# A change to a kernel

A Trainium2 kernel in Tile. Each change is traced through the code before it is run; then its result is given, and at the end why.

## The inputs

From the reference program:

~~~python
D_MODEL = 1024
BATCH = 1
SEQ = 256
DEPTH = 2
HEAD_DIM = 64
MIX_WIDTH = D_MODEL
N_MIXERS = 4
GROUP_WIDTH = MIX_WIDTH // N_MIXERS
DIL_HEADS = GROUP_WIDTH // HEAD_DIM
DIL_PATTERNS = ((128, 1), (512, 4), (2048, 16))
DIL_MAX_WIN = 2048
Q_BLOCK = 128
NSA_HEADS = GROUP_WIDTH // HEAD_DIM
NSA_CMP_LEN = 32
NSA_CMP_STRIDE = 16
NSA_CMP_HIDDEN = 256
NSA_SEL_LEN = 64
NSA_TOPN = 16
NSA_WIN = 512
NSA_BRANCHES = 3
FORCE_BONUS = 1.0e4
GLA_HEADS = 4
GLA_DV = GROUP_WIDTH // GLA_HEADS
GLA_DK = GLA_DV // 2
GLA_RANK = 16
GLA_TAU = 16.0
GLA_CHUNK = 16
S5_GROUP = 16
S5_GROUPS = GROUP_WIDTH // S5_GROUP
S5_STATE = 64
D_FF = 2752
N_EXPERTS = 8
TOP_K = 2
D_FF_EXPERT = 3584
N_SOFTMAX_HEADS = DIL_HEADS + NSA_HEADS
EPS = 1e-6
NEG_INF = -1e30
PROJ_WIDTH = sum(w for _, w in PROJ_LAYOUT)
kernel_name = "hybrid_parallel_mixer_block"
~~~

The reference program's inputs, by name, type and shape:

~~~text
x: float32 [1, 256, 1024]
norm1_g: float32 [2, 1024]
w_in: float32 [2, 1024, 2460]
dil_qk_g: float32 [2, 2, 64]
nsa_qk_g: float32 [2, 4, 64]
nsa_cmp_pos: float32 [2, 2, 32, 64]
nsa_cmp_w1: float32 [2, 2, 2048, 256]
nsa_cmp_w2: float32 [2, 2, 256, 64]
gla_wa2: float32 [2, 16, 128]
gla_ba: float32 [2, 128]
gla_norm_g: float32 [2, 64]
s5_a_re: float32 [2, 16, 64]
s5_a_im: float32 [2, 16, 64]
s5_b_re: float32 [2, 16, 64, 16]
s5_b_im: float32 [2, 16, 64, 16]
s5_c_re: float32 [2, 16, 16, 64]
s5_c_im: float32 [2, 16, 16, 64]
s5_d: float32 [2, 256]
s5_log_dt: float32 [2, 16]
s5_glu_w: float32 [2, 256, 256]
s5_glu_b: float32 [2, 256]
out_norm_g: float32 [2, 1024]
w_out: float32 [2, 1024, 1024]
norm2_g: float32 [2, 1024]
ffn_w_gate: float32 [1, 1024, 2752]
ffn_w_up: float32 [1, 1024, 2752]
ffn_w_down: float32 [1, 2752, 1024]
moe_router_w: float32 [1, 1024, 8]
moe_router_b: float32 [1, 8]
moe_w_gate: float32 [1, 8, 1024, 3584]
moe_w_up: float32 [1, 8, 1024, 3584]
moe_w_down: float32 [1, 8, 3584, 1024]
~~~

## The kernel

This version passes the check below. Parts that the changes do not touch are left out, as marked.

~~~python
import math
from contextlib import ExitStack
import numpy as np
import concourse.bass as bass
import concourse.tile as tile
from concourse import mybir
F32 = mybir.dt.float32
F32R = mybir.dt.float32r
I32 = mybir.dt.int32
AF = mybir.ActivationFunctionType
ALU = mybir.AluOpType
AX = mybir.AxisListType
E = mybir.EngineType
P = 128
D = 1024
# ... lines 16 to 20 left out
NE = 8
# ... lines 22 to 35 left out
TWO_PI = 2.0 * math.pi
PI_A = 6.28125
PI_B = 0.0019350051879882812
# ... lines 39 to 42 left out
PI_C = TWO_PI - PI_A - PI_B
# ... lines 44 to 47 left out
               ("gla_k", 128), ("gla_v", 256), ("gla_a", 16), ("gla_r", 256), ("s5_u", 256)):
    OFF[_n] = (_o, _w)
    _o += _w
PAR = {}
_o = 0
for _n, _w in (("on", 8), ("dqg", 1), ("dkg", 2), ("nqg", 1), ("kcg", 2), ("ksw", 1),
               ("pos", 32), ("w2k", 256), ("w2v", 128), ("wa2", 128), ("gng", 64), ("s5d", 2),
               ("gw", 512), ("gb", 2), ("br", 256), ("bi", 256), ("cr", 256), ("ci", 256)):
    PAR[_n] = (_o, _w)
    _o += _w
PARW = _o
CST = {}
_o = 0
for _n, _w in (("id", 128), ("o256", 128), ("b64", 128), ("sl", 32), ("hm", 4), ("h2", 2), ("du", 256)):
# ... lines 62 to 69 stand in the diff
CAW = 2304
def _constants():
    c = np.zeros((P, CSTW), np.float32)
    def put(n, v):
        o, w = CST[n]
        c[:, o:o + w] = np.asarray(v, np.float32).reshape(P, w)
    p = np.arange(P)
    put("id", np.eye(P))
    put("o256", np.full((P, P), 1.0 / 256))
    put("b64", (p[:, None] // 64 == p[None, :] // 64) / 64.0)
    put("hm", p[:, None] // 32 == np.arange(4)[None, :])
    put("sl", (p[:, None] % 32 == np.arange(32)[None, :] % 16) & (np.arange(32)[None, :] % 16 < 15)
        & (p[:, None] // 64 == np.arange(32)[None, :] // 16))
    put("h2", p[:, None] // 64 == np.arange(2)[None, :])
    put("du", np.concatenate([p[:, None] == (p % 64 + 64 * i)[None, :] for i in range(2)], 1))
    e = np.arange(8)
    cm = np.zeros((P, CMW), np.float32)
# ... lines 87 to 92 stand in the diff
    t, tp = p[:, None], p[None, :]
    for l in range(7):
        w = 1 << l
        mid = tp // (2 * w) * (2 * w) + w
        sec = tp % (2 * w) >= w
        M[:, l] = np.where(sec, (mid <= t) & (t <= tp), (tp < t) & (t < mid))
        i2 = np.arange(64)[None, :]
        i = i2 // w * 2 * w + w + i2 % w
        mk[:, l] = (t // (2 * w) == i // (2 * w)) & (t % (2 * w) < w)
    M[:, 8] = M[:, 6]
    M[:, 7] = t > tp
    M[:, 9] = t <= tp
    g[:, :1280] = M.reshape(P, -1)
    g[:, 1280:] = mk.reshape(P, -1)
    a = np.zeros((P, CAW), np.float32)
    d = 128 + p[:, None] - np.arange(256)[None, :]
    mult = (d <= 128).astype(np.float64) + (d % 4 == 0) + (d % 16 == 0)
    ok = (d >= 0) & (mult > 0)
    lnm = np.log(np.where(ok, mult, 1.0))
# ... lines 112 to 115 left out
    sl = (2.0 ** (-2.0 * np.arange(4) - 1))[None, None, :, None]
    dist = tt - (cc * 16 + 31)
    val = (dist >= 0) & (cc < 15) & (sl > 0)
    a[:, 0:1024] = bd.reshape(P, -1)
    a[:, 1024:2048] = bn.reshape(P, -1)
    a[:, 2048:2176] = np.where(val, -sl * dist, NEGB).reshape(P, -1)
    a[:, 2176:2304] = val.reshape(P, -1)
    return c, g, a, cm
def _layout(inp):
# ... lines 125 to 127 left out
    r["cst"], r["cg"], r["ca"], r["cm"] = _constants()
    L = NL
    par = np.zeros((L, P, PARW), np.float32)
    def put(n, l, v, rows=slice(None)):
# ... lines 132 to 135 left out
    for l in range(L):
# ... lines 137 to 148 left out
        put("pos", l, f["nsa_cmp_pos"][l].reshape(2, 16, P).transpose(2, 0, 1))
# ... lines 150 to 152 left out
        put("wa2", l, f["gla_wa2"][l], slice(0, 16))
        put("wa2", l, f["gla_ba"][l][None], slice(64, 65))
# ... lines 155 to 176 left out
    def cols(l, *names):
        out = []
        for n in names:
            if isinstance(n, int):
                out.append(np.zeros((D, n), np.float32))
            else:
                o, w = OFF[n]
                out.append(f["w_in"][l][:, o:o + w])
# ... lines 185 to 208 left out
    for g in range(FFG):
        a, b = 256 * g, min(256 * g + 256, D_FF)
        for i, k in enumerate(("ffn_w_gate", "ffn_w_up")):
# ... lines 212 to 220 left out
    moe = np.empty((NE, 7, 6, P, 2048), np.float32)
    for i, k in enumerate(("moe_w_gate", "moe_w_up")):
        w = f[k][0].reshape(NE, 2, 4, P, 7, 512)
        moe[:, :, 2 * i:2 * i + 2] = w.transpose(0, 4, 1, 3, 2, 5).reshape(NE, 7, 2, P, 2048)
    w = f["moe_w_down"][0].reshape(NE, 7, 2, 2, P, D)
    moe[:, :, 4:6] = w.transpose(0, 1, 2, 4, 3, 5).reshape(NE, 7, 2, P, 2048)
    r["moe"] = moe
# ... lines 228 to 230 left out
class Build:
# ... lines 232 to 239 left out
    def mm(self, out, lhsT, rhs, start, stop):
        self.nc.tensor.matmul(out, lhsT, rhs, start=start, stop=stop, skip_group_check=True)
    def weights(self, cx, name, ring, hl, keep=0):
        self.ring, self.nhl, self.iraw, self.ihl, self.keep = ring, hl, 0, 0, keep
        if ring.strip("w"):
            self.wx = cx.enter_context(self.tc.tile_pool(name=name, bufs=1, side="right", reuse_waits="tile"))
    def load(self, src, cuts=1, halves=2):
        ring = self.ring
        c = ring[self.iraw % len(ring)]
        t = (self.wp if c == "w" else self.wx).tile([P, 2048], F32, name="raw", tag="raw" + c, bufs=ring.count(c))
        for c in range(cuts):
            s = slice(2048 // cuts * c, 2048 // cuts * (c + 1))
            s = slice(s.start, min(s.stop, 1024 * halves))
            i = self.nc.sync.dma_start(t[:, s], src[:, s])
            if self.iraw < self.keep:
                self.tc.keep_in_program_order(i)
        self.iraw += 1
        return [t[:, 1024 * i:1024 * i + 1024] for i in range(halves)]
    def split(self, raw, g=None, tail=None, start=1, key=None, place=None):
        out = []
        for j, r in enumerate(raw):
            eng = g[j] if type(g) is tuple else g
            if key is not None and LO[self.l][2 * key + j] == "g":
                eng = self.nc.gpsimd
            if place and j == 0:
                hi, lo = place
                r = r.rearrange("p (a b) -> p a b", a=8)
            else:
                i = self.ihl % (HL + self.nhl)
                self.ihl += 1
                pool, n = (self.wx, self.nhl) if i < self.nhl else (self.wp, HL)
                hi = pool.tile([P, 1024], F32R, name="whi", tag="whi", bufs=n)
                lo = pool.tile([P, 1024], F32R, name="wlo", tag="wlo", bufs=n)
            self.last_hi = self.nc.scalar.activation(hi, r, AF.Copy).ins
            def sub(lo=lo, r=r, hi=hi, eng=eng or self.nc.vector):
                self.last_lo = eng.tensor_sub(lo, r, hi.bitcast(F32)).ins
            if tail is not None and j >= start:
                tail.append(sub)
            else:
                sub()
            out.append((hi, lo))
        return out
# ... lines 282 to 289 left out
    def rsqrt(self, pool, out, in_, scale, tag):
        nc = self.nc
        nc.scalar.activation(out, in_, AF.Ln, bias=self.eps, scale=scale)
        nc.scalar.activation(out, out, AF.Exp, scale=-0.5)
    def run(self):
        tc, nc, a = self.tc, self.nc, self.a
        with ExitStack() as ctx:
            self.cp = ctx.enter_context(tc.tile_pool(name="cp", bufs=1))
# ... lines 298 to 303 left out
            self.wp = ctx.enter_context(tc.tile_pool(name="wp", bufs=1, reuse_waits="tile"))
            with tc.tile_pool(name="tabp", bufs=1, reuse_waits="tile") as self.tabp:
                s5p = self.tabp.tile([P, 72], F32, name="s5p")
                nc.scalar.dma_start(s5p, a["s5p"])
                for T in range(2):
                    for h in range(2):
                        c = slice(512 * h, 512 * h + 512)
# ... lines 311 to 326 left out
            self.moe()
    def poly8(self, pool, x, coef, f, n):
        g = self.nc.vector
        bc = lambda t, m: t[:, None, :].to_broadcast([P, m, n])
# ... lines 331 to 335 left out
        ev, od = (coef[:, 4 * f * i:4 * f * i + 4 * f, None].to_broadcast([P, 4 * f, n]) for i in range(2))
# ... lines 337 to 347 left out
    def reduce_(self, pool, x, n, inv, parts):
        g = self.nc.vector
        k, r, t = (pool.tile([P, n], F32, name=f"rd{i}", tag=f"rd{i}") for i in range(3))
        g.tensor_scalar(k, x, inv, MAGIC, op0=ALU.mult, op1=ALU.add)
        g.tensor_scalar(k, k, -MAGIC, None, op0=ALU.add)
        for c in parts:
            g.tensor_scalar(t, k, -c, None, op0=ALU.mult)
# ... lines 355 to 357 left out
    def exp_acc(self, out, in_, pool, n, coef):
        g = self.nc.vector
        x = pool.tile([P, n], F32, name="eax", tag="eax")
        ti = pool.tile([P, n], I32, name="eai", tag="eai")
# ... lines 362 to 364 left out
        g.tensor_scalar(k, k, 127.0, 8388608.0, op0=ALU.add, op1=ALU.mult)
        g.tensor_copy(ti, k)
        g.tensor_mul(out, q[:, 0], ti.bitcast(F32))
    def s5_setup(self, s5p):
# ... lines 369 to 375 left out
        with tc.tile_pool(name="s5t", bufs=1, side="right") as sp:
# ... lines 377 to 387 left out
            _, r = self.reduce_(sp, th, n, 1.0 / TWO_PI, (PI_A, PI_B, PI_C))
# ... lines 389 to 449 left out
    def norm_T(self, pool, gain, hi, lo, tags, first=None):
# ... lines 451 to 455 left out
        half = [slice(512 * h, 512 * h + 512) for h in range(2)]
        with self.tc.manual_schedule(engines={E.Activation, E.DVE}):
# ... lines 458 to 463 left out
        for T in range(2):
# ... lines 465 to 478 left out
        for kp in range(4):
# ... lines 480 to 492 left out
        self.last = (i1.ins, self.last_lo if first else i2.ins)
    def after(self):
        cx = ExitStack()
# ... lines 496 to 500 left out
        for _ in range(n):
            self.mm(t, w, x, True, True)
    def layer(self, l):
        tc, nc, a = self.tc, self.nc, self.a
        with ExitStack() as lx:
            self.weights(lx, f"wl{l}", "w" * RAW, 0)
            hp = lx.enter_context(tc.tile_pool(name=f"hp{l}", bufs=2, reuse_waits="tile"))
            lp = lx.enter_context(tc.tile_pool(name=f"lp{l}", bufs=1, reuse_waits="tile"))
# ... lines 509 to 512 left out
            self.pp = lx.enter_context(tc.tile_pool(name=f"pp{l}", bufs=1, space=bass.MemoryType.PSUM, reuse_waits="tile"))
            self.mixers(l, hp, lp)
    def ps(self, tag, shape, name):
        return self.pp.tile(shape, F32, name=name, tag=tag, bufs=self.psb[tag])
    def groups_T(self, hT, groups, tail=False):
        hi, lo = hT
        late = []
# ... lines 520 to 539 left out
        for j, W in enumerate(W2):
            self.groups_T(self.hT, [(W, p[:, j], True)])
        return p
    def mixers(self, l, hp, lp):
        tc, nc, a = self.tc, self.nc, self.a
        self.l = l
        hi = hp.tile([P, 8, S], F32R, name="hhi", tag="hT")
        lo = hp.tile([P, 8, S], F32R, name="hlo", tag="hT")
# ... lines 548 to 552 left out
        with tc.tile_pool(name=f"np{l}", bufs=1, reuse_waits="tile") as npool:
            if l == 0:
                ones = npool.tile([P, P], mybir.dt.bfloat16, name="ones")
# ... lines 556 to 558 left out
        self.hT = (hi, lo)
        with ExitStack() as mx:
            ap, sp, gp = (mx.enter_context(tc.tile_pool(name=f"{n}{l}", bufs=1, reuse_waits="tile"))
# ... lines 562 to 565 left out
            for ch in ORDER[l]:
                if ch == " ":
                    continue
                if ch == "M":
                    self.mh = hp.tile([P, 8, S], F32R, name="mhi", tag="hT")
# ... lines 571 to 582 left out
    def wout(self, l, m):
        ws = [c for c in ORDER[l] if c in "0123"]
        W = self.split(self.load(self.a["wout"][l, m]), key=10 + m)
        first, last = m == int(ws[0]), m == int(ws[-1])
        for T in range(2):
            s = slice(T * P, T * P + P)
            for h in range(2):
                po = self.acc[2 * T + h]
                c = slice(512 * h, 512 * h + 512)
                for kk in range(2):
                    k = 2 * m + kk
                    wh, wl = W[kk]
# ... lines 595 to 609 left out
    def p_kc(self):
# ... lines 611 to 619 left out
        pc = self.ps("a", [P, 2, S], "w_cmp")
# ... lines 621 to 624 left out
        pos = self.par_("pos").rearrange("p (a j) -> p a j", a=2)
# ... lines 626 to 663 left out
    def p_gv(self):
        nc, r, lp, win = self.nc, self.r, self.lp, self.a["win"][self.l]
        hi, lo = self.hT
# ... lines 667 to 680 left out
        for T in range(2):
            nc.scalar.activation(gv[:, T], pv[T], AF.Copy)
        yield
    def p_gr(self):
        nc, r, gp, win = self.nc, self.r, self.gp, self.a["win"][self.l]
        hi, lo = self.hT
        p = self.ps("w", [P, 2, S], "w_gr")
        for jj, (wh, wl) in enumerate(self.split(self.load(win[9]), key=9)):
# ... lines 689 to 704 left out
        for T in range(2):
            nc.scalar.activation(sq[:, T], y[:, T], AF.Square, accum_out=ss[:, T:T + 1])
        self.rsqrt(ap, rs, ss, 1.0 / S, "xr")
        for T in range(2):
# ... lines 709 to 740 left out
        nc.scalar.activation(out, out, AF.Exp, scale=-1.0)
# ... lines 742 to 825 left out
    def m_gla(self):
# ... lines 827 to 832 left out
        M = cg[:, 0:1280].rearrange("p (l t) -> p l t", l=10)
# ... lines 834 to 839 left out
        for T in range(2):
# ... lines 841 to 852 left out
        for T in range(2):
            self.mm(dp[:, T], qk[:, T * P:T * P + P], self.cst_("hm"), True, True)
        ds = gp.tile([P, 2, 4], F32, name="gds")
        v.tensor_copy(ds, dp)
        idb = self.cst_("id")[:, None, :].to_broadcast([P, 4, P])
        for T in range(2):
            g.tensor_mul(ST[:, T], idb, ds[:, T, :, None].to_broadcast([P, 4, P]))
        yield
        for lp in range(4):
# ... lines 862 to 865 left out
            E = gp.tile([P, 2, S], F32, name="gE")
# ... lines 867 to 900 left out
        for h in range(4):
            hh = slice(64 * h, 64 * h + 64)
# ... lines 903 to 908 left out
        v.tensor_reduce(ss, sq, axis=AX.X, op=ALU.add)
# ... lines 910 to 933 left out
    def m_dil(self):
        nc, ap, ca, r = self.nc, self.ap, self.r["ca"], self.r
        v, g = nc.vector, nc.gpsimd
        idn = self.cst_("id")
# ... lines 938 to 964 left out
        pt = ap.tile([P, 4, P], F32, name="pt", bufs=2)
# ... lines 966 to 970 left out
        for tl in range(2):
# ... lines 972 to 980 left out
            pt = ap.tile([P, 2, 2, P], F32, name="pt", bufs=2)
            nc.scalar.activation(pt, t, AF.Copy)
            for pr in range(2):
                h = 2 * tl + pr
                c = slice(256 + 64 * h, 256 + 64 * h + 64)
                for k in range(2):
                    self.mm(op[:, 4 + h], pt[:, pr, k], gv[:, k, c], k == 0, k == 1)
# ... lines 988 to 991 left out
        v.tensor_mul(y.rearrange("p t (h d) -> p (t h) d", d=64), op, rc[:, :, None].to_broadcast([P, 8, 64]))
# ... lines 993 to 996 left out
    def m_nsa(self):
        nc, ap, r = self.nc, self.ap, self.r
        v, g = nc.vector, nc.gpsimd
        idn = self.cst_("id")
# ... lines 1001 to 1004 left out
        v.scalar_tensor_tensor(flat(qn), flat(nq), self.par_("nqg"), rr, op0=ALU.mult, op1=ALU.mult)
# ... lines 1006 to 1010 left out
        nc.scalar.activation(nvT, nk[:, 1], AF.Copy)
        rr = self.qknorm(nk[:, 0])
        kn = ap.tile([P, S], F32, name="nkn")
        v.scalar_tensor_tensor(kn, nk[:, 0], self.par_("ksw"), rr, op0=ALU.mult, op1=ALU.mult)
        nv = self.lp.tile([P, 2, P], F32, name="nv")
        t = self.ps("t", [P, 2, P], "nvt")
        for T in range(2):
            nc.tensor.transpose(t[:, T], nvT[:, T * P:T * P + P], idn)
        nc.scalar.activation(nv, t, AF.Copy)
# ... lines 1020 to 1023 left out
        for pr in range(2):
            v.tensor_scalar(kz[:, pr], kd, self.cst_("h2")[:, pr:pr + 1], None, op0=ALU.mult)
# ... lines 1026 to 1030 left out
        for tl in range(2):
# ... lines 1032 to 1035 left out
            for pr in range(2):
                for br in range(2):
                    i = 4 * tl + 2 * pr + br
                    self.softmax_seg(p0[:, pr, br], s0[:, pr, br], bn[:, 2 * tl + pr, P:S], nm[:, i:i + 1], den[:, i:i + 1])
                    nc.tensor.transpose(t[:, pr, br], p0[:, pr, br], idn)
            pt = ap.tile([P, 2, 2, P], F32, name="pt", bufs=2)
            nc.scalar.activation(pt, t, AF.Copy)
            for pr in range(2):
                for br in range(2):
                    self.mm(op[:, 4 * tl + 2 * pr + br], pt[:, pr, br], nv[:, 0, 64 * br:64 * br + 64], True, True)
            yield
        nc.scalar.activation(osb[:, 0], op, AF.Copy)
        op = self.ps("o", [P, 8, 64], "no1")
        for h in range(4):
# ... lines 1050 to 1054 left out
            for br in range(2):
                i = 8 + 2 * h + br
                self.softmax_seg(p1[:, br], s1[:, br], bn[:, h, :], nm[:, i:i + 1], den[:, i:i + 1])
                for k in range(2):
                    nc.tensor.transpose(t[:, br, k], p1[:, br, k * P:k * P + P], idn)
            pt = ap.tile([P, 2, 2, P], F32, name="pt", bufs=2)
            nc.scalar.activation(pt, t, AF.Copy)
            for br in range(2):
                for k in range(2):
                    self.mm(op[:, 2 * h + br], pt[:, br, k], nv[:, k, 64 * br:64 * br + 64], k == 0, k == 1)
            if h < 3:
                yield
        nc.scalar.activation(osb[:, 1], op, AF.Copy)
        yield
    def m_cmp(self):
        nc, ap, r = self.nc, self.ap, self.r
        v, g = nc.vector, nc.gpsimd
        idn = self.cst_("id")
        blk = r["blk"]
        hid = self.ps("o", [P, S], "chid")
        for j in range(2):
            raws = [self.load(self.a["cw1"][self.l, i, j]) for i in range(2)]
# ... lines 1077 to 1084 left out
        nc.scalar.activation(hr, hid, AF.Copy)
        hp = self.ps("t", [P, 2, 32], "chT")
        for k in range(2):
            self.mm(hp[:, k], hr[:, k * P:k * P + P], self.cst_("sl"), True, True)
        hT = ap.tile([P, 2, 32], F32, name="chT")
# ... lines 1090 to 1092 left out
        self.gelu(hT, hy, [P, 2, 32])
        hV = ap.tile([P, 2, 4, 32], F32, name="chV")
        g.memset(hV, 0.0)
        g.tensor_copy(hV[:, :, :, 0:16], hT[:, :, None, 16:32].to_broadcast([P, 2, 4, 16]))
# ... lines 1097 to 1099 left out
        for k in range(2):
            self.mm(kc, w2k[:, k], hT[:, k, 0:16], k == 0, k == 1)
# ... lines 1102 to 1111 left out
        for pr in range(2):
            v.scalar_tensor_tensor(kcz[:, pr], kcs, kg[:, pr:pr + 1], rr, op0=ALU.mult, op1=ALU.mult)
# ... lines 1114 to 1118 left out
        for h in range(4):
            v.tensor_scalar(vb[:, h], vc, hm[:, h:h + 1], None, op0=ALU.mult)
# ... lines 1121 to 1125 left out
        for T in range(2):
            nc.tensor.transpose(gt[:, T, 0:12], ag[32:44, T * P:T * P + P], idn[32:44, 32:44])
        ga = ap.tile([P, 2, 12], F32, name="nga")
        nc.scalar.activation(ga, gt[:, :, 0:12], AF.Exp, scale=-1.0)
        v.tensor_scalar(ga, ga, 1.0, 1e37, op0=ALU.add, op1=ALU.min)
# ... lines 1131 to 1133 left out
        for T in range(2):
# ... lines 1135 to 1138 left out
        v.scalar_tensor_tensor(cp, csv, 0.125, cb, op0=ALU.mult, op1=ALU.add)
        cm = ap.tile([P, 8], F32, name="ncm")
        v.tensor_reduce(cm, cp, axis=AX.X, op=ALU.max)
        v.tensor_sub(cp, cp, cm[:, :, None].to_broadcast([P, 8, 16]))
        nc.scalar.activation(cp, cp, AF.Exp)
        v.tensor_reduce(cm, cp, axis=AX.X, op=ALU.add)
        v.reciprocal(cm, cm)
        v.tensor_mul(cm.rearrange("p (t h) -> p t h", t=2), cm.rearrange("p (t h) -> p t h", t=2), gav[:, :, :, 0])
# ... lines 1147 to 1149 left out
        v.tensor_mul(cpp[:, :, 0:16], cp, cm[:, :, None].to_broadcast([P, 8, 16]))
        t = self.ps("t", [P, 2, P], "nct")
        for T in range(2):
            nc.tensor.transpose(t[:, T], cpp[:, 4 * T:4 * T + 4].rearrange("p a b -> p (a b)"), idn)
# ... lines 1154 to 1156 left out
        for T in range(2):
            self.mm(oc[:, T], cpt[:, T], vb.rearrange("p h d -> p (h d)"), True, True)
        y = self.sp.tile([P, 2, S], F32, name="ny", tag="s5cc")
        nc.scalar.activation(y, oc, AF.Copy)
# ... lines 1161 to 1167 left out
        g.tensor_mul(ov, ov, rc[:, :, None].to_broadcast([P, 16, 64]))
# ... lines 1169 to 1177 left out
    def ffn(self, l):
        tc, nc, a = self.tc, self.nc, self.a
        v = nc.vector
        with ExitStack() as cx:
            fp = cx.enter_context(tc.tile_pool(name="fp", bufs=2, reuse_waits="tile"))
            self.weights(cx, "fw", "w" * RAW + "x" * 3, 2)
            self.ihl = 1
            self.psb = {"w": 4, "y": 4}
            self.pp = cx.enter_context(tc.tile_pool(name="fpp", bufs=1, space=bass.MemoryType.PSUM, reuse_waits="tile"))
            hi = fp.tile([P, 8, S], F32R, name="fhi", bufs=1)
            lo = fp.tile([P, 8, S], F32R, name="flo", bufs=1)
            pre = self.split(self.load(a["ffn"][0, 0]))
            with tc.tile_pool(name="fnp", bufs=1, reuse_waits="tile") as npool:
                self.norm_T(npool, self.gn[:, 2 * l + 1], hi, lo, "yyyy")
            hT = (hi, lo)
            y = [[self.ps("y", [P, 512], f"fy{T}{h}") for h in range(2)] for T in range(2)]
            def gateup(g):
                with self.after():
                    Wg = self.split(self.load(a["ffn"][g, 0])) if g else pre
                    Wu = self.split(self.load(a["ffn"][g, 1], 1, 2 if g < FFG - 1 else 1))
                hs = []
                ps = [self.ps("w", [P, 2, S], "fgu") for _ in range(2)]
                if g == 0:
                    for i, W in enumerate((Wg, Wu)):
                        self.groups_T(hT, [(W[j], ps[j][:, i], True) for j in range(2)])
                for j in range(2):
                    p = ps[j]
                    if g:
                        for i, W in enumerate((Wg, Wu)):
                            if j < len(W):
                                self.groups_T(hT, [(W[j], p[:, i], True)])
                    n = P if j < len(Wu) else P // 2
                    s = fp.tile([P, S], F32, name="fs")[:n]
                    self.silu = nc.scalar.activation(s, p[:n, 0], AF.Silu).ins
                    v.tensor_mul(s, s, p[:, 1] if n == P else p[n:, 0])
                    hh = fp.tile([P, S], F32R, name="fhh", bufs=4)[:n]
                    hl = fp.tile([P, S], F32R, name="fhl", bufs=4)[:n]
                    nc.scalar.activation(hh, s, AF.Copy)
                    v.tensor_sub(hl, s, hh.bitcast(F32))
                    hs.append((hh, hl))
                return hs
            def down(g, hs):
                W = self.split(self.load(a["ffn"][g, 2]))
                tiles = [(j, T) for j in range(2) for T in range(2)]
                if g == FFG - 1:
                    tiles.sort(key=lambda q: q[1])
                for j, T in tiles:
                    hh, hl = hs[j]
                    wh, wl = (w[:hh.shape[0]] for w in W[j])
                    s = slice(T * P, T * P + P)
                    for h in range(2):
                        c = slice(512 * h, 512 * h + 512)
                        f, e = g == 0 and j == 0, g == FFG - 1 and j == 1
                        self.mm(y[T][h], hh[:, s], wh[:, c], f, False)
                        self.mm(y[T][h], hh[:, s], wl[:, c], False, False)
                        self.mm(y[T][h], hl[:, s], wh[:, c], False, e)
# ... lines 1234 to 1243 left out
            for T in range(2):
                for h in range(2):
                    c = slice(512 * h, 512 * h + 512)
                    v.tensor_add(self.x[:, T, c], self.x[:, T, c], y[T][h])
            self.dump(f"xf{l}", self.x)
    def route(self, mo, then):
        tc, nc, a = self.tc, self.nc, self.a
        v, g = nc.vector, nc.gpsimd
        idn = self.cst_("id")
        xh = self.kp.tile([P, 2, D], F32R, name="xh")
        xl = self.kp.tile([P, 2, D], F32R, name="xl")
        self.g2 = g2 = self.gn[:, 3]
        M = lambda shape, name: mo.tile([P] + shape, F32, name=name)
        cm, rw, rb = self.cm, self.rw, self.rb
# ... lines 1258 to 1267 stand in the diff
        g.tensor_mul(rwg, rw, g2[:, :, None].to_broadcast([P, 8, 8]))
        with tc.tile_pool(name="rt", bufs=1, reuse_waits="tile") as rp:
            xT = rp.tile([P, 8, 2, P], F32, name="rxT")
            xn = rp.tile([P, 2, D], F32, name="rxn")
            ps = [[self.ps(n, [P, 4, P], "rtr") for _ in range(2)] for n in "wc"]
            t = self.ps("t", [P, 2, 8, 8], "rlg")
            square = lambda T: nc.scalar.activation(xn[:, T], self.x[:, T], AF.Square, accum_out=ss[:, T:T + 1])
            root = lambda T: self.rsqrt(mo, rs[:, T:T + 1], ss[:, T:T + 1], 1.0 / D, "nr")
            def turned(T):
                for k in range(8):
                    nc.tensor.transpose(ps[T][k // 4][:, k % 4], self.x[:, T, k * P:k * P + P], idn)
                nc.scalar.activation(xT[:, 0:4, T], ps[T][0], AF.Copy)
                v.tensor_copy(xT[:, 4:8, T], ps[T][1])
            then(0, (g, v), None)
            square(0)
            root(0)
            turned(0)
            square(1)
            turned(1)
            root(1)
            for T in range(2):
                for k in range(8):
                    self.mm(t[:, T], xT[:, k, T], rwg[:, k, None].to_broadcast([P, 8, 8]), k == 0, k == 7)
            self.warm(xT[:, 0, 1], xT[:, 0, 1], 10)
            for T in range(2):
                v.tensor_scalar(xn[:, T], self.x[:, T], rs[:, T:T + 1], None, op0=ALU.mult)
                nc.scalar.activation(xh[:, T], xn[:, T], AF.Copy)
                g.tensor_sub(xl[:, T], xn[:, T], xh[:, T].bitcast(F32))
            for T in range(2):
                v.scalar_tensor_tensor(lg[:, T], t[:, T, 0], rs[:, T:T + 1], rb, op0=ALU.mult, op1=ALU.add)
            tail = []
            then(1, (g, v), tail)
            self.dump("lg", lg)
            lr = lg[:, :, None, :].to_broadcast([P, 2, 8, 8])
            lc = lg[:, :, :, None].to_broadcast([P, 2, 8, 8])
            G, Q = (rp.tile([P, 2, 8, 8], F32, name=n) for n in ("rG", "rQ"))
            v.tensor_tensor(G, lr, lc, op=ALU.is_gt)
            v.tensor_tensor(Q, lr, lc, op=ALU.is_ge)
            lt = cm[:, 0:64].rearrange("p (e f) -> p e f", e=8)[:, None].to_broadcast([P, 2, 8, 8])
            v.copy_predicated(G, lt.bitcast(I32), Q)
            v.tensor_reduce(rank, G, axis=AX.X, op=ALU.add)
        v.tensor_scalar(sel, rank, 1.5, None, op0=ALU.is_lt)
        m, w = M([2, 2], "rm"), M([2, 2], "rwt")
        pp_ = self.ps("t", [P, 2, 8], "rpos")
        tri = cm[:, 192:320]
        self.mm(pp_, tri, sel, True, False)
        self.mm(pp_[:, 1], ones, sel[:, 0], False, True)
        v.tensor_scalar(ii[:, 0], rank, 0.5, None, op0=ALU.is_lt)
        v.tensor_sub(ii[:, 1], sel, ii[:, 0])
# ... lines 1317 to 1350 stand in the diff
    def experts(self):
        tc, nc, a = self.tc, self.nc, self.a
        v, g = nc.vector, nc.gpsimd
        idn = self.cst_("id")
        with ExitStack() as cx:
            ip = cx.enter_context(tc.tile_pool(name="ip", bufs=1, side="right", reuse_waits="tile"))
            self.weights(cx, "mw", "wwabcdefghiwww", 1, 14)
            raws = [self.load(a["moe"][0, 0, i]) for i in range(2)]
            self.rb = ip.tile([P, 8], F32, name="rb")
            self.cm = ip.tile([P, CMW], F32, name="cm")
            self.rw = ip.tile([P, 8, 8], F32, name="rw")
            for t, src in ((self.rw, a["rw"].rearrange("p (k e) -> p k e", k=8)), (self.rb, a["rb"]), (self.cm, a["cm"])):
                tc.keep_in_program_order(nc.sync.dma_start(t, src))
            mo = cx.enter_context(tc.tile_pool(name="mo", bufs=1, reuse_waits="tile"))
            self.psb = {"w": 3, "y": 2, "t": 1, "c": 2}
            self.pp = cx.enter_context(tc.tile_pool(name="mpp", bufs=1, space=bass.MemoryType.PSUM, reuse_waits="tile"))
            pre = []
            cx.enter_context(tc.manual_schedule(engines={E.Activation, E.DVE, E.Pool}))
            def then(i, eng, tail):
                pre.insert(0, self.split(raws[i], eng, tail, 0))
# ... lines 1371 to 1418 stand in the diff
                    p = self.ps("w", [P, 512], f"mgu{w}")
                    for hf in range(2):
                        W = get(e, c, 2 * w + hf)
                        for kk in range(4):
                            k = 4 * hf + kk
# ... lines 1424 to 1456 stand in the diff
                        j = 2 * i + jj
# ... lines 1458 to 1466 stand in the diff
                def out():
                    for hf in range(2):
                        yh, yl = rows(e, hf)
                        q = y[hf].rearrange("p (a b) -> p a b", a=4)
                        nc.scalar.activation(yh, q, AF.Copy)
                        v.tensor_sub(yl, q, yh.bitcast(F32))
                late.append(out)
            def combine(e, DT, T, hf):
                yh, yl = rows(e, hf)
                p = self.ps("c", [P, 512], "mco")
                q = p.rearrange("p (a b) -> p a b", a=4)
                self.mm(q, DT[:, T], yh, True, False)
                self.mm(q, DT[:, T], yl, False, True)
                c = slice(512 * hf, 512 * hf + 512)
                late.append(lambda: v.scalar_tensor_tensor(
                    self.x[:, T, c], p, comb[:, T, e:e + 1], self.x[:, T, c], op0=ALU.mult, op1=ALU.add))
                return c
            def flush():
# ... lines 1485 to 1523 stand in the diff
            flush()
            for hf in range(2):
                for T in range(2):
                    c = combine(pe, DT[pe], T, hf)
                    flush()
                    (nc.scalar if T else nc.sync).dma_start(self.out[:, T, c], self.x[:, T, c])
        return xh, xl
    def overflow(self, xh, xl):
        tc, nc, a = self.tc, self.nc, self.a
        v = nc.vector
        idn = self.cst_("id")
        n = nc.values_load(self.ovf[0:1, 0:1], min_val=0, max_val=P)
        with tc.If(n > 0), ExitStack() as cx:
            op = cx.enter_context(tc.tile_pool(name="ovp", bufs=1))
            dp = cx.enter_context(tc.tile_pool(name="ovd", bufs=1, space=bass.MemoryType.DRAM))
            self.psb = {"w": 2, "t": 1, "y": 4}
            self.pp = cx.enter_context(tc.tile_pool(name="ovps", bufs=1, space=bass.MemoryType.PSUM))
            cd = dp.tile([NE, P, 2], F32, name="ocd")
            cwt = op.tile([P, 8, 2], F32, name="ocwt")
            v.tensor_copy(cwt, self.cw2.rearrange("p t e -> p e t"))
            nc.sync.dma_start(cd.rearrange("e p t -> p e t"), cwt)
            xn = op.tile([P, 2, D], F32, name="oxn")
            v.tensor_add(xn, xh.bitcast(F32), xl.bitcast(F32))
            hT = op.tile([P, 8, S], F32, name="ohT")
            for k in range(8):
                t = self.ps("t", [P, 2, P], "otr")
                for T in range(2):
                    nc.tensor.transpose(t[:, T], xn[:, T, k * P:k * P + P], idn)
                v.tensor_scalar(hT[:, k], t.rearrange("p a b -> p (a b)"), self.g2[:, k:k + 1], None, op0=ALU.mult)
            with tc.For_i(0, NE, 1) as e:
                cw = op.tile([P, 2], F32, name="ocw")
                nc.sync.dma_start(cw, cd[bass.ds(e, 1)].rearrange("o p t -> p (o t)"))
                y = [[self.ps("y", [P, 512], f"oy{T}{h}") for h in range(2)] for T in range(2)]
                for c in range(7):
                    ws = []
                    for i in range(6):
                        w = op.tile([P, 2048], F32, name=f"ow{i}")
                        nc.sync.dma_start(w, a["moe"][bass.ds(e, 1), c, i].rearrange("o p f -> p (o f)"))
                        ws.append(w)
                    for j in range(4):
                        p = self.ps("w", [P, 2, S], "ogu")
                        for i in range(2):
                            for k in range(8):
                                o = 512 * (k % 4) + P * j
                                self.mm(p[:, i], ws[2 * i + k // 4][:, o:o + P], hT[:, k], k == 0, k == 7)
                        h = op.tile([P, S], F32, name="oh", bufs=2)
                        nc.scalar.activation(h, p[:, 0], AF.Silu)
                        v.tensor_mul(h, h, p[:, 1])
                        for T in range(2):
                            for hf in range(2):
                                o = 1024 * (j % 2) + 512 * hf
                                self.mm(y[T][hf], h[:, T * P:T * P + P], ws[4 + j // 2][:, o:o + 512],
                                        c == 0 and j == 0, c == 6 and j == 3)
                for T in range(2):
                    for hf in range(2):
                        c = slice(512 * hf, 512 * hf + 512)
                        v.scalar_tensor_tensor(self.x[:, T, c], y[T][hf], cw[:, T:T + 1], self.x[:, T, c],
                                               op0=ALU.mult, op1=ALU.add)
            nc.sync.dma_start(self.out, self.x)
_INS = ["x", "gn", "cst", "cg", "ca", "cm", "par", "s5p", "win", "wout", "cw1", "ffn", "moe", "rw", "rb"]
# ... lines 1584 to 1597 left out
~~~

## The check

Each version is built for the chip and then run in the instruction-level simulator with its race detector on. The run must end, and the outputs must be finite and agree with the reference within bounds. A version can fail by a data race, a semaphore race, a deadlock, NaN or inf, wrong values, a read of memory that it has not written, or a refusal by the build. The simulator fills memory that was never written with NaN and refuses most reads of bytes that still belong to an earlier tile. Tile gives a tile its slot at its first write; tiles of one tag take their slots in the order in which the code first writes them, while other ready work may be reordered; a deadlock over slots is found when the kernel is built. The race detector takes semaphore waits and drains, with what follows from them, as order. Queue order serves between TensorE's matmuls and transposes, except in the row-tile case below; on another engine it does not order a compute instruction's write after an earlier compute instruction's read, whatever the distance. It also counts as data races, when nothing orders them, two engines on one PSUM bank and 32-partition quadrant, reads included; two matmuls from different row tiles of one tiling mode into one bank and quadrant; and two Pool instructions in which different Q7 cores both read or both write the same 16 partitions, the cores being counted from each operand's start partition. A wait on an engine's compute instruction covers its earlier compute instructions. Most reads of SBUF or PSUM bytes last written under another tensor's name are refused, padding included.

## Change 1, to the kernel above

~~~diff
--- before.py
+++ after.py
@@ -62,8 +62,9 @@
     CST[_n] = (_o, _w)
     _o += _w
 CSTW = _o
-CM = {"lt": (0, 64), "iota": (64, 128), "tri": (192, 128)}
-CMW = 320
+CM = {"lt": (0, 64), "iota": (64, 128), "tri": (192, 128), "half": (320, 128), "key": (448, 8), "no": (456, 8)}
+CMW = 464
+NHEAVY = 4
 CG = {"M": (0, 1280), "mk": (1280, 448)}
 CGW = 1728
 CA = {"bd": (0, 1024), "bn": (1024, 1024), "cb": (2048, 128), "cv": (2176, 128)}
@@ -87,6 +88,9 @@
     cm[:, 0:64] = (e[None, :] < e[:, None]).reshape(1, 64)
     cm[:, 64:192] = p[None, :] + 1
     cm[:, 192:320] = p[:, None] <= p[None, :]
+    cm[:, 320:448] = p[None, :] % 64 + 1
+    cm[:, 448:456] = 7 - e + 8192 * (e == 0)
+    cm[:, 456:464] = e
     g = np.zeros((P, CGW), np.float32)
     M = np.zeros((P, 10, P), np.float32)
     mk = np.zeros((P, 7, 64), np.float32)
@@ -1258,10 +1262,13 @@
         ones = M([P], "ones")
         g.memset(ones, 1.0)
         Dm = mo.tile([P, 2, 2, P], F32R, name="Dm")
-        comb = M([2, 8], "comb")
+        table = M([4, 8], "rtab")
+        pos, comb = table[:, 0:2], table[:, 2:4]
+        slot = M([4, 8], "rslot")
+        self.order = mo.tile([P, 8], I32, name="rorder")
         self.cw2 = self.kp.tile([P, 2, 8], F32, name="cw2")
         self.ovf = self.kp.tile([P, 1], I32, name="ovf")
-        pos, lg, rank, sel = (M([2, 8], n) for n in ("pos", "rlgs", "rrank", "rsel"))
+        lg, rank, sel = (M([2, 8], n) for n in ("rlgs", "rrank", "rsel"))
         ii, tm = (M([2, 2, 8], n) for n in ("ri", "rtm"))
         ss, rs = M([2], "rss"), M([2], "rrs")
         rwg = M([8, 8], "rwg")
@@ -1317,34 +1324,57 @@
         v.tensor_mul(tm, ii, lg[:, None].to_broadcast([P, 2, 2, 8]))
         v.tensor_reduce(m, tm, axis=AX.X, op=ALU.add)
         v.tensor_mul(pos, pp_, sel)
-        def onehot(e):
+        def onehot(group):
+            c = CM["half" if group[0] >= NHEAVY else "iota"][0]
             for T in range(2):
-                for i in range(2):
-                    v.tensor_scalar(Dm[:, T, i], cm[:, 64:192], pos[:, T, e + i:e + i + 1], None, op0=ALU.is_equal)
+                for i, n in enumerate(group):
+                    q = slot[:, T, n:n + 1] if n else pos[:, T, 0:1]
+                    v.tensor_scalar(Dm[:, T, i], cm[:, c:c + P], q, None, op0=ALU.is_equal)
+        cn, key, erank, cap = (M([8], n) for n in ("rcn", "rkey", "rer", "rcap"))
+        pm = M([8, 8], "rpm")
+        no = cm[:, 456:464]
+        mx = M([1], "rmx")
         def count():
-            cn = self.ps("t", [P, 8], "rcn")
+            q = self.ps("t", [P, 8], "rcn")
             for T in range(2):
-                self.mm(cn, ones, sel[:, T], T == 0, T == 1)
-            v.tensor_reduce(mx, cn, axis=AX.X, op=ALU.max)
-        mx = M([1], "rmx")
+                self.mm(q, ones, sel[:, T], T == 0, T == 1)
+            v.tensor_copy(cn, q)
+        def arrange():
+            pt = self.mp.tile([P, 4, 8, 8], F32, name="rpt", tag="DT")
+            v.tensor_mul(pt, table[:, :, None, :].to_broadcast([P, 4, 8, 8]), pm[:, None].to_broadcast([P, 4, 8, 8]))
+            v.tensor_reduce(slot, pt, axis=AX.X, op=ALU.add)
         rest = [
+            count,
+            lambda: v.scalar_tensor_tensor(key, cn, 8.0, cm[:, 448:456], op0=ALU.mult, op1=ALU.add),
+            lambda: v.tensor_tensor(pm, key[:, None, :].to_broadcast([P, 8, 8]),
+                                    key[:, :, None].to_broadcast([P, 8, 8]), op=ALU.is_gt),
+            lambda: v.tensor_reduce(erank, pm, axis=AX.X, op=ALU.add),
+            lambda: v.tensor_tensor(pm, erank[:, None, :].to_broadcast([P, 8, 8]),
+                                    no[:, :, None].to_broadcast([P, 8, 8]), op=ALU.is_equal),
             lambda: v.tensor_scalar(w[:, 0], w[:, 1], 1.0, None, op0=ALU.add),
             lambda: v.reciprocal(w[:, 0], w[:, 0]),
             lambda: v.tensor_mul(w[:, 1], w[:, 1], w[:, 0]),
             lambda: v.tensor_mul(ii, ii, w[:, :, :, None].to_broadcast([P, 2, 2, 8])),
             lambda: v.tensor_add(comb, ii[:, 0], ii[:, 1]),
-            count,
-            lambda: v.tensor_scalar(mx, mx, -float(P), 0.0, op0=ALU.add, op1=ALU.max),
+            arrange,
+            lambda: v.tensor_mul(pm, pm, no[:, None, :].to_broadcast([P, 8, 8])),
+            lambda: v.tensor_reduce(key, pm, axis=AX.X, op=ALU.add),
+            lambda: v.tensor_copy(self.order, key),
+            lambda: v.tensor_scalar(cap, erank, NHEAVY - 0.5, 64.0, op0=ALU.is_lt, op1=ALU.mult),
+            lambda: v.tensor_scalar(cap, cap, 64.0, None, op0=ALU.add),
+            lambda: v.tensor_tensor(tm[:, 0], pos, cap[:, None, :].to_broadcast([P, 2, 8]), op=ALU.is_gt),
+            lambda: v.tensor_mul(self.cw2, tm[:, 0], comb),
+            lambda: v.tensor_sub(cap, cn, cap),
+            lambda: v.tensor_reduce(mx, cap, axis=AX.X, op=ALU.max),
+            lambda: v.tensor_scalar(mx, mx, 0.0, None, op0=ALU.max),
             lambda: v.tensor_copy(self.ovf, mx),
-            lambda: v.tensor_scalar(tm[:, 0], pos, P + 0.5, None, op0=ALU.is_gt),
-            lambda: v.tensor_mul(self.cw2, tm[:, 0], comb),
         ]
-        onehot(0)
+        onehot((0,))
         v.tensor_sub(w[:, 1], m[:, 1], m[:, 0])
         nc.scalar.activation(w[:, 1], w[:, 1], AF.Exp)
         for f in tail:
             f()
-        return xh, xl, Dm, comb, onehot, rest
+        return xh, xl, Dm, slot[:, 2:4], onehot, rest
     def moe(self):
         with self.tc.tile_pool(name="kp", bufs=1, reuse_waits="tile") as self.kp:
             self.overflow(*self.experts())
@@ -1371,48 +1401,67 @@
                 if i == 0:
                     raws.append(self.load(a["moe"][0, 0, 2]))
             xh, xl, Dm, comb, onehot, rest = self.route(mo, then)
-            mp = cx.enter_context(tc.tile_pool(name="mp", bufs=2, reuse_waits="tile"))
+            mp = self.mp = cx.enter_context(tc.tile_pool(name="mp", bufs=2, reuse_waits="tile"))
             Xh, Xl = (mp.tile([P, 8, 3, P], F32R, name=n, bufs=1) for n in ("Xh", "Xl"))
             def place(e):
                 return (1 + e // 2 % 2) if e % 2 else 0
             late = []
+            reg = {0: 0}
+            def source(e, c, i):
+                if e == 0:
+                    return a["moe"][0, c, i]
+                if e not in reg:
+                    reg[e] = nc.values_load(self.order[0:1, e:e + 1], engines=(E.SP,), min_val=0, max_val=NE - 1,
+                                            skip_runtime_bounds_check_because="it is a rank of eight")
+                return a["moe"][bass.ds(reg[e], 1), c, i].rearrange("o p f -> p (o f)")
             def get(*i):
                 if pre:
                     return pre.pop()
                 if i == (0, 0, 2):
                     W = third + self.split(raws[2][1:])
                 else:
-                    W = self.split(self.load(a["moe"][i], 2 if i == (NE - 1, 6, 5) else 1))
+                    W = self.split(self.load(source(*i), 2 if i == (NE - 1, 6, 5) else 1))
                 flush()
-                if rest and i > (0, 2):
+                if rest and i > (0, 1):
                     rest.pop(0)()
                 return W
-            def gather(e, kp, tag):
-                sl = slice(0, place(e + 1) + 1, place(e + 1))
-                p = self.ps(tag, [P, 2, 2, P], "mgat")
-                for j in range(2):
-                    c = slice((2 * kp + j) * P, (2 * kp + j) * P + P)
+            def gather(group, part, tag):
+                n = len(group)
+                m = 4 // n
+                sl = slice(0, place(group[1]) + 1, place(group[1])) if n > 1 else slice(place(group[0]), place(group[0]) + 1)
+                p = self.ps(tag, [P, m, n, P], "mgat")
+                for j in range(m):
+                    c = slice((m * part + j) * P, (m * part + j) * P + P)
                     for T in range(2):
-                        r = Dm[:, T]
+                        r = Dm[:, T, 0:n]
                         self.mm(p[:, j], xh[:, T, c], r, T == 0, False)
                         self.mm(p[:, j], xl[:, T, c], r, False, T == 1)
+                few = group[0] >= NHEAVY
+                hi, lo = (slice(0, 64), slice(64, P)) if few else (slice(0, P),) * 2
                 def out():
-                    for j in range(2):
-                        k = 2 * kp + j
-                        nc.scalar.activation(Xh[:, k, sl], p[:, j], AF.Copy, scale=self.g2[:, k:k + 1])
-                    for j in range(2):
-                        k = 2 * kp + j
-                        v.scalar_tensor_tensor(Xl[:, k, sl], p[:, j], self.g2[:, k:k + 1], Xh[:, k, sl].bitcast(F32),
-                                               op0=ALU.mult, op1=ALU.subtract)
+                    for j in range(m):
+                        k = m * part + j
+                        nc.scalar.activation(Xh[:, k, sl, hi], p[:, j, :, hi], AF.Copy, scale=self.g2[:, k:k + 1])
+                    for j in range(m):
+                        k = m * part + j
+                        v.scalar_tensor_tensor((Xh if few else Xl)[:, k, sl, lo], p[:, j, :, lo], self.g2[:, k:k + 1],
+                                               Xh[:, k, sl, hi].bitcast(F32), op0=ALU.mult, op1=ALU.subtract)
                 return out
-            def slots(e):
+            def slots(i):
                 t = self.ps("t", [P, 2, P], "mdt")
                 for T in range(2):
-                    nc.tensor.transpose(t[:, T], Dm[:, T, e % 2].bitcast(F32), idn)
+                    nc.tensor.transpose(t[:, T], Dm[:, T, i].bitcast(F32), idn)
                 DT = mp.tile([P, 2, P], F32R, name="DT")
                 late.append(lambda: nc.scalar.activation(DT, t, AF.Copy))
                 return DT
+            def products(out, x, w, first, last):
+                wh, wl = w
+                self.mm(out, x[0], wh, first, False)
+                self.mm(out, x[0], wl, False, last and len(x) == 1)
+                if len(x) > 1:
+                    self.mm(out, x[1], wh, False, last)
             def gateup(e, c, mids):
+                few = e >= NHEAVY
                 j = place(e)
                 ps = []
                 for w in range(2):
@@ -1424,33 +1473,64 @@
                             wh, wl = W[kk // 2]
                             n, o = (4, p.rearrange("p (a b) -> p a b", a=4)) if len(wh.shape) == 3 else (512, p)
                             s = slice(n * (kk % 2), n * (kk % 2) + n)
-                            self.mm(o, Xh[:, k, j], wh[:, s], k == 0, False)
-                            self.mm(o, Xh[:, k, j], wl[:, s], False, False)
-                            self.mm(o, Xl[:, k, j], wh[:, s], False, k == 7)
+                            x = [q[:, k, j] for q in ((Xh,) if few else (Xh, Xl))]
+                            products(o, x, (wh[:, s], wl[:, s]), k == 0, k == 7)
                     ps.append(p)
                     for fn in mids[w]:
                         fn()
-                h = mp.tile([P, 512], F32, name="mh", bufs=1)
+                if few:
+                    gs = mp.tile([P, 512], F32, name="mgs", tag="mh", bufs=1)
+                    late.append(lambda: nc.scalar.activation(gs, ps[0], AF.Copy))
+                    return [gs, ps[1]]
+                h = mp.tile([P, 512], F32, name="mh", tag="mh", bufs=1)
                 def out():
                     nc.scalar.activation(h, ps[0], AF.Silu)
                     v.tensor_mul(h, h, ps[1])
                 late.append(out)
-                return h
-            def turn(h, hT, last=False):
+                return (h,)
+            def store_up(hs):
+                us = mp.tile([P, 512], F32, name="mus", tag="mhl", bufs=1)
+                nc.scalar.activation(us, hs[1], AF.Copy)
+                hs[1] = us
+            def turned(h):
                 t = self.ps("t", [P, 4, P], "mht")
                 for j in range(4):
                     nc.tensor.transpose(t[:, j], h[:, j * P:j * P + P], idn)
+                return t
+            def turn(hs, hT, last=False):
+                t = turned(hs[0])
                 if last:
                     hh, hl = (q[:, 0:4, 0] for q in (Xh, Xl))
                 else:
-                    hh, hl = (mp.tile([P, 4, P], F32R, name=n, bufs=1) for n in ("mhh", "mhl"))
+                    hh, hl = (mp.tile([P, 4, P], F32R, name=n, tag=n, bufs=1) for n in ("mhh", "mhl"))
                 hT += [hh, hl]
                 def out():
                     nc.scalar.activation(hh, t, AF.Copy)
                     v.tensor_sub(hl, t, hh.bitcast(F32))
                 late.append(out)
+            def turn_gate(hs, hT):
+                t = turned(hs[0])
+                s = mp.tile([P, 4, 64], F32, name="mfs", tag="mh", bufs=1)
+                hT.append(s)
+                def out():
+                    nc.scalar.activation(s, t[:, :, 64:P], AF.Copy)
+                    v.tensor_add(s, t[:, :, 0:64], s)
+                    nc.scalar.activation(s, s, AF.Silu)
+                late.append(out)
+            def turn_up(hs, hT, last=False):
+                t = turned(hs[1])
+                s = hT.pop()
+                u = mp.tile([P, 4, 64], F32, name="mfu", tag="mhl", bufs=1)
+                hx = Xh[:, 0:4, 0] if last else mp.tile([P, 4, P], F32R, name="mhx", tag="mhh", bufs=1)
+                hT.append(hx)
+                def out():
+                    nc.scalar.activation(u, t[:, :, 64:P], AF.Copy)
+                    v.tensor_add(u, t[:, :, 0:64], u)
+                    v.tensor_mul(s, s, u)
+                    nc.scalar.activation(hx[:, :, 0:64], s, AF.Copy)
+                    v.tensor_sub(hx[:, :, 64:P], s, hx[:, :, 0:64].bitcast(F32))
+                late.append(out)
             def down(e, c, y, hT):
-                hh, hl = hT
                 for i in range(2):
                     W = get(e, c, 4 + i)
                     for jj in range(2):
@@ -1458,9 +1538,8 @@
                         wh, wl = W[jj]
                         for hf in range(2):
                             s = slice(512 * hf, 512 * hf + 512)
-                            self.mm(y[hf], hh[:, j], wh[:, s], c == 0 and j == 0, False)
-                            self.mm(y[hf], hh[:, j], wl[:, s], False, False)
-                            self.mm(y[hf], hl[:, j], wh[:, s], False, c == 6 and j == 3)
+                            products(y[hf], [q[:, j] for q in hT], (wh[:, s], wl[:, s]),
+                                     c == 0 and j == 0, c == 6 and j == 3)
             def rows(e, hf):
                 return [t[:, 4 * hf:4 * hf + 4, place(e)] for t in (Xh, Xl)]
             def collect(e, y):
@@ -1485,39 +1564,53 @@
                 while late:
                     late.pop(0)()
             third = self.split(raws[2][:1], g, place=[t[:, :, 2] for t in (Xh, Xl)])
-            for kp in range(4):
-                gather(0, kp, "ccyy"[kp])()
+            for part in range(2):
+                gather((0,), part, "c")()
             todo, prev = [], None
             DT = [None] * NE
+            groups = {0: ((1,), 4, 5, 2), 1: ((2, 3), 1, 2, 4), 3: ((4, 5), 1, 2, 4), 5: ((6, 7), 1, 2, 4)}
             for e in range(NE):
                 y = [self.ps("y", [P, 512], f"my{i}") for i in range(2)]
                 for c in range(7):
                     mids = [[], []]
+                    hT = []
                     if prev:
-                        pe, pc, py, ph = prev
-                        hT = []
-                        mids[0].append(lambda: turn(ph, hT))
+                        ph = prev[3]
+                        if len(ph) == 1:
+                            mids[0].append(lambda: turn(ph, hT))
+                        else:
+                            turn_gate(ph, hT)
+                            mids[0].append(lambda: turn_up(ph, hT))
                     if todo:
                         for T in range(2):
                             mids[T].append(lambda T=T, q=todo[0]: [combine(q, DT[q], T, hf) for hf in range(2)])
                         todo = []
-                    if e % 2 and e + 1 < NE and 2 <= c < 6:
-                        mids[0].append(lambda: late.append(gather(e + 1, c - 2, "c")))
+                    if e in groups:
+                        group, hot, first, n = groups[e]
+                        if first <= c < first + n:
+                            mids[0].append(lambda: late.append(gather(group, c - first, "c")))
                     h = gateup(e, c, mids)
                     if prev:
+                        pe, pc, py, _ = prev
                         down(pe, pc, py, hT)
                         if pc == 6:
                             collect(pe, py)
                             todo = [pe]
+                    if len(h) > 1:
+                        late.append(lambda h=h: store_up(h))
                     prev = (e, c, y, h)
-                    if e % 2 == 0 and c in (2, 4):
-                        DT[e + c // 4] = slots(e + c // 4)
-                    if e % 2 and e + 1 < NE and c == 1:
-                        late.append(lambda: onehot(e + 1))
+                    if e < 2 and c == 0:
+                        DT[e] = slots(0)
+                    if e and e % 2 == 0 and c in (2, 4):
+                        DT[e + c // 4] = slots(c // 4)
+                    if e in groups and c == hot:
+                        late.append(lambda: onehot(group))
             pe, pc, py, ph = prev
             flush()
             hT = []
-            turn(ph, hT, True)
+            turn_gate(ph, hT)
+            flush()
+            turn_up(ph, hT, True)
             flush()
             down(pe, pc, py, hT)
             collect(pe, py)
~~~

### Trace

1. Hunks in order.
- CM gains "half" (320,128), "key" (448,8) and "no" (456,8). CMW goes from 320 to 464, and NHEAVY=4 is new.
- `_constants` fills cm columns 320 to 463.
- `route`: pos and comb become slices of `table`; `slot`, `order`, cn, key, erank, cap and pm are added. `rest` grows, `onehot(group)` changes, and `arrange` borrows the mp tag "DT".
- `experts`: `source` reads the expert number into an SP register. `gather` takes groups. Ranks 4 to 7 are "few" and keep hi in columns 0-63 and lo in 64-127 of Xh.
- New helpers `products`, `store_up`, `turn_gate` and `turn_up` use tags mh, mhh, mhl and PSUM tag t (bufs 1).
- The main loop has a new schedule, and the tail turns in two stages.

2. Constants. 192+128=320, 320+128=448, 448+8=456, 456+8=464: no gaps, and every column is written. Growth is 576 B in cm plus under 1 KiB of small mo tiles. The SBUF total cannot be formed from the printed lines.

3. Ranking. key = 8·cn + 7 - e, plus 8192 for expert 0. Keys are distinct, exact in fp32, and expert 0 is always first. `pm[e,f] = key[f] > key[e]` summed over f gives erank. Then `pm[n,e] = erank[e]==n`. `arrange` sums table[r,e]·pm[n,e] over e, giving slot[r,n]. Next, pm·no summed gives order[n]=e. pm is overwritten only after arrange, and the tracker sees those accesses.

4. Are `slot` and `order` written in time? `i > (0, 1)` is false for every (0,0,x) and true from (0,1,0). Chunk c=1 pops 4 (its down is (0,0,4..5), which pops none), c=2 pops 6, and c=3 pops 6. Item 11, `arrange`, goes at (0,3,0); item 14, `order`, at (0,3,3). All 22 are out by the end of c=4. `onehot((1,))` is queued at c=4 and flushed at c=5. The register for e=1 is loaded at get(1,0,0). Both follow their writers. `onehot((0,))` runs in route but reads pos only, which `v.tensor_mul(pos, pp_, sel)` has filled.

5. Closures. `late.append(lambda: onehot(group))` runs at the next get, before `group` is rebound at the next grouped e. The gather mids run inside the same gateup. `store_up` binds h=h.

6. Dm lifetime.
- Group 0: slots at e=0 c=0.
- Group 1: onehot at e=0 c=4, gather at c=5,6 (m=4, two parts, k 0-7), slots(0) at e=1 c=0.
- Group (2,3): onehot at e=1 c=1, gather c=2..5 (m=2), slots at e=2 c=2,4.
- Next onehot: e=3 c=1. Nothing is overwritten early.

7. X places. place = 0,1,0,2,0,1,0,2. Group 1 writes place 1, idle during e=0. Group (2,3) writes places 0 and 2 from e=1 c=2; combine(0) read place 0 at e=1 c=1, and the `third` weights in place 2 were used at e=0 c=0. Group (4,5) writes 0 and 1 at e=3 after combine(2). Group (6,7) writes 0 and 2 at e=5 after combine(4). The tail's `Xh[:, 0:4, 0]` is free after combine(6) at e=7 c=1, and rank 7 sits in place 2.

8. Tag DT, bufs 2: DT[0] at e=0, rpt at e=0 c=3, DT[1] flushed at e=1 c=1, before combine(0). Does DT[1] need DT[0]'s slot? A strict rotation would make ACT wait on a later matmul. Slots, however, come from a free pool, and rpt's slot is released by its reduce, so DT[1] takes that one. DT[2] at e=2 c=2 follows combine(1) at c=1; DT[4] and DT[5] follow combine(2) and combine(3). rpt and DT are both 1024 B.

9. Few arithmetic. `p[:, j, :, lo]` holds the same tokens as hi, because "half" is p%64+1, so `p*g2 - Xh[hi]` is the low part. Gate rows 0-63 hold hi·W and rows 64-127 lo·W. After the transpose the two 64-column halves are added, then Silu, then times up. hx again holds hi|lo. The y halves are summed by combine, since DT has a one at slot s and at s+64. `products` with one x ends on the wl matmul when last. Values agree.

10. Tags mh, mhl, mhh over a few-chunk.
- gs (mh) is flushed in down's first get.
- us (mhl) is queued after down and written at the next first get, after the previous hl or u is finished.
- mfs (mh) is written after gs's transposes.
- mfu (mhl) is written after us's transposes; mhx after the preceding down's reads.
- The next gs is queued after turn_up's out, which w=1's get flushes.
No tile needs a slot held by a later reader. `hs[1]` is already us when turn_up runs, because mids[0] follows the flush.

11. PSUM. Tag w has 3 banks: ps[1] of the previous chunk is copied at the first get, before more than one further w tile is in use. Tag t: `turn_gate` is called before any flush, and at e=4 c=3 the late list still holds `activation(DT, t)` for slots' t. Is that a cycle? PE's gate transposes wait for the DT copy. ACT's order is store_up copy, DT copy, then mfs; neither of the first two needs the gate transposes. No cycle. The gather tile is 512 fp32, one bank; each j finishes before the next `start` clears bits, and the data stay.

12. Operands. `v.tensor_add(s, t[:, :, 0:64], s)` has one PSUM input, and VectorE may take one. Pool gets no new PSUM operand. All DVE inputs start at partition 0. `arrange`'s broadcasts have three free dims. ACT and DVE reads of t follow each other through s, so they cannot overlap in the bank; in `turn_up` `tensor_add(u, …, u)` likewise waits on u.

13. Dynamic loads: `bass.ds(reg[e], 1)…rearrange` is the form the overflow already uses; only the input is read. Values are 0..7. SP's wait on `order` depends only on e=0 work, whose loads come earlier.

14. Overflow. cap is 128 or 64 per real expert, cw2 uses pos and comb by real expert, and the loop there runs over real experts: consistent. With cap 64 the branch may run where it did not before; its lines are unchanged, each hazard is between tracked tiles, and the `self.out` write is repeated in full.

15. Weighing. No fault was found. The riskiest access is gate `t` taken before the pending DT copy; ACT's order in step 11 closes it. Next is DT[1]'s slot, closed by rpt's release. The leftover risk is space and the overflow branch. The forecast is a pass.

Verdict before the run: it passes the check (chance of passing: 72 in 100).

### Result

The version passed the check.

## Why change 1 passed

A near version deadlocked:

~~~text
DeadlockException: Deadlock detected!
Tile mus_10046 (needed by I-10058, InstActivation from kernel.py::1484) is waiting for a slot of tag 'mhl' of pool 'mp' (bufs=1); all of that tag's slots are held by mhl_10005.
Tile raw_10416 (needed by I-10417, InstDMACopy from kernel.py::257) is waiting for a slot of tag 'rawb' of pool 'mw' (bufs=1); all of that tag's slots are held by raw_10071.
If the tiles on a line above must be live at the same time, raise bufs= for their tag or give some of them another tag.
  line 1683, in kernel: with tile.TileContext(nc) as tc:
~~~

From that version to this one (the hunks that bear on the fault; 3 others are left out):

~~~diff
--- before.py
+++ after.py
@@ -1479,10 +1480,7 @@
                         fn()
                 if few:
-                    gs, us = (mp.tile([P, 512], F32, name=n, tag=t, bufs=1) for n, t in (("mgs", "mh"), ("mus", "mhl")))
-                    def out():
-                        nc.scalar.activation(gs, ps[0], AF.Copy)
-                        nc.scalar.activation(us, ps[1], AF.Copy)
-                    late.append(out)
-                    return gs, us
+                    gs = mp.tile([P, 512], F32, name="mgs", tag="mh", bufs=1)
+                    late.append(lambda: nc.scalar.activation(gs, ps[0], AF.Copy))
+                    return [gs, ps[1]]
                 h = mp.tile([P, 512], F32, name="mh", tag="mh", bufs=1)
                 def out():
@@ -1491,4 +1489,8 @@
                 late.append(out)
                 return (h,)
+            def store_up(hs):
+                us = mp.tile([P, 512], F32, name="mus", tag="mhl", bufs=1)
+                nc.scalar.activation(us, hs[1], AF.Copy)
+                hs[1] = us
             def turned(h):
                 t = self.ps("t", [P, 4, P], "mht")
@@ -1595,4 +1597,6 @@
                             collect(pe, py)
                             todo = [pe]
+                    if len(h) > 1:
+                        late.append(lambda h=h: store_up(h))
                     prev = (e, c, y, h)
                     if e < 2 and c == 0:
~~~

The easiest place to break is the first compact chunk after a full one, e=4 c=0. There `down(pe, pc, py, hT)` still multiplies with `hl`, tag "mhl", bufs=1, and `us` shares that tag.

In the near version `late.append(out)` queued the `us` copy before `down`. The first `get` in `down` flushed it onto ACT. It needed the slot of `hl`, which is freed only by `down`'s matmuls. Some of those need the second `get`'s weights, whose split comes later on ACT under `manual_schedule`. That closes a cycle.

The message gives the `mus_10046` wait, I-10058 and the holder `mhl_10005`. `raw_10071`, held in "rawb", is likely a load whose split stands behind I-10058. The chunk and that link are inferred.

In the passing version `late.append(lambda h=h: store_up(h))` comes after `down`, so the copy reaches ACT at the next chunk's first `get`, behind every split those matmuls need. `[gs, ps[1]]` keeps the up product in PSUM meanwhile; tag "w" has 3 banks, and the copy frees one before the second further tile.

Deciding rule: a one-slot tag's new writer must not precede, on an in-order engine, work its old reader needs. Code and message give it. The build stopped, so no program existed.

On a chip. No chip run of this version is shown, and a pass in the simulator leaves that open.

The trace in hindsight. Step 10 decided it: "us (mhl) is queued after down and written at the next first get, after the previous hl or u is finished". That is the order the near version lacked, though the trace did not spell out the ACT cycle, and step 15 ranked gate `t` and DT[1]'s slot as riskier.

Recounted: `arrange` is item 11 and `order` item 14 of 22, with 4, 10, 16 and 22 popped after c=1 to c=4; rpt and DT are 1024 B each.

Step 2 left the space total open, since it rests on unprinted lines; the build settles that it fits. Whether the overflow branch of step 14 was taken is not shown.

To carry over. When a new tile takes over a bufs=1 tag on a manually ordered engine, check at the hand-over trip that its write is issued behind everything the old tile's last readers need from that engine, here the weight splits for `down`.
